# A change to a kernel

A Trainium2 kernel in raw Bass. Each change is traced through the code before it is run; then its result is given, and at the end why.

## The inputs

From the reference program:

~~~python
D_MODEL = 1024
BATCH = 1
SEQ = 256
DEPTH = 2
N_A_LAYERS = DEPTH // 2
N_B_LAYERS = DEPTH - N_A_LAYERS
HEAD_DIM = 64
RWKV_HEADS = D_MODEL // HEAD_DIM
DECAY_LORA = 64
AAA_LORA = 64
GATE_LORA = 160
ATTN_HEADS = D_MODEL // HEAD_DIM
KV_HEADS = 4
GROUP = ATTN_HEADS // KV_HEADS
WINDOW = 128
BLOCK = 128
D_FF = 2816
CONV_WIDTH = 3
RMS_EPS = 1e-6
GN_EPS = 64e-5
NEG_INF = -1e30
N_MIXERS = 2
CHUNK = 128
GMLP_WIDTH = 2 * D_MODEL
GMLP_GROUPS = 8
GMLP_GROUP_DIM = GMLP_WIDTH // GMLP_GROUPS
FOX_HEAD_DIM = 64
FOX_HEADS = D_MODEL // FOX_HEAD_DIM
FOX_WIDTH = FOX_HEADS * FOX_HEAD_DIM
Q_BLOCK = 128
D_FF_2 = 4 * D_MODEL
N_GMLP = (DEPTH + 1) // 2
N_FOX = DEPTH // 2
LN_EPS = 1e-5
_drawn_inputs = setup_inputs
def setup_inputs(seed=0):
    out = dict(first_inputs(seed))
    for name, value in second_inputs(seed + 1).items():
        if name != "x":
            out[name + "_2"] = value
    return out
def setup_inputs(seed=0):
    import zlib
    import numpy as np
    out = dict(_drawn_inputs(seed))
    spreads = {}
    factors = {'w_decay1': 8.0,
     'w_decay2': 8.0,
     'sinks': 5.565,
     'conv_b': 3.408,
     'gmlp_ln_g_2': 8.0,
     'gmlp_ln_b_2': 8.0,
     'fox_q_g_2': 30.947,
     'fox_k_g_2': 33.54,
     'mix_norm_g_2': 5.824,
     'mlp_norm_g_2': 3.805}
    for name, (base, spread) in spreads.items():
        noise = np.random.default_rng([zlib.crc32(name.encode()), seed]).standard_normal(out[name].shape)
        drawn = base * np.exp(spread * noise) if base else spread * noise
        out[name] = __import__('jax').numpy.asarray(drawn.astype(out[name].dtype))
    for name, factor in factors.items():
        out[name] = (out[name] * factor).astype(out[name].dtype)
    return out
~~~

## The kernel

This version passes the check below. Parts that the changes do not touch are left out, as marked.

~~~python
from contextlib import ExitStack
import concourse.bass as bass
from concourse import mybir
ACT = mybir.ActivationFunctionType
ALU = mybir.AluOpType
F32 = mybir.dt.float32
F32R = mybir.dt.float32r
AXX = mybir.AxisListType.X
P = 128
T = 256
NT = T // P
D = 1024
# ... lines 13 to 18 left out
NPG = 2048 // 256
# ... lines 20 to 35 left out
def weight_stream(A):
# ... lines 37 to 73 left out
    phase("gu", [u(gin, 256 * p) for p in range(NPG)])
    phase("gd", [d(A["gmlp_w_out_2"][0], 256 * p) for p in range(NPG)])
# ... lines 76 to 97 left out
def build(nc, A, out):
# ... lines 99 to 105 left out
    with ExitStack() as ctx:
# ... lines 107 to 687 left out
        def _(pe):
# ... lines 689 to 1091 left out
            for g in range(NPG):
# ... lines 1093 to 1095 left out
            mu_, md, HP0 = unit0(at["gu"]), unit0(at["gd"]), 2 * NP1
            vg = S(G_V, 4096).rearrange("p (n c) -> p n c", c=2048)
            wst = S(G_W, 1024).rearrange("p (g t) -> p g t", t=P)
            def gate_up(p):
# ... lines 1100 to 1103 left out
                for j in range(2):
                    u_unit(pe, mu_ + 2 * p + j, bank(4 + p % 4, T, T * j), xn_hi, xn_lo)
# ... lines 1106 to 1116 left out
            def gate_down(q):
                pe.wait_ge(hlo_done, HP0 + q + 1)
                if q == 0:
                    pe.wait_ge(act_done, HP0 + NPG)
                h, l = hid(xm_hi, q % 3), hid(xm_lo, q % 3)
                if q == NPG - 1:
                    d_last_pair(pe, md + 2 * q, h, l, 4)
                    return
                for j in range(2):
                    d_unit(pe, md + 2 * q + j, h[:, j, :], l[:, j, :], q == 0 and j == 0, False, base=4)
            for p in range(NPG - 1):
# ... lines 1128 to 1130 left out
            gate_up(NPG - 1)
            spatial(2)
            spatial(3)
            for q in range(NPG):
                gate_down(q)
                if q + 4 < NPG:
                    spatial(q + 4)
            def mlp(l, split):
                m0, HP0 = unit0(at[f"mlp{l}"]), 2 * NP1 + NPG + l * NP2
# ... lines 1140 to 1215 left out
        def _(act):
            nxt = [0]
            def upto(m):
                while nxt[0] < m:
                    split_hi(act, nxt[0])
                    nxt[0] += 1
# ... lines 1222 to 1458 left out
                    for k in range(5, 9):
                        split_hi(act, u0 + k, i)
                upto(m0 + 7)
                with act.Fori(0, 4) as i:
                    whole(1, i)
                    whole(2, i)
                for q, ends in FFN_TAIL:
                    taps(q)
                    split_all(split_hi, act, m0, ends[0])
                    gelu(q)
                    split_all(split_hi, act, m0, ends[1])
                    hid_hi(q)
                    nxt[0] = split_all(split_hi, act, m0, ends[2])
            conv_ffn(0)
            boundary(2, unit0(at["kvd"]), 1)
            split_x(2, 3, V_KVG, xm_hi)
            split_x(3, 3, V_NORM + 32, xn_hi)
            m = unit0(at["kvd"])
            upto(m + 6)
            act.wait_ge(unit_done, m + 4)
            kdup = S(W_KD, 1024).rearrange("p (n g r c) -> p n g r c", g=4, r=2, c=HD)
            for tok in range(NT):
                k_tok = bank(4 + tok, 256).rearrange("p (g c) -> p g c", c=HD)
                A_(kdup[:, tok, :, :, :], k_tok.unsqueeze(2).to_broadcast([P, 4, 2, HD]), ACT.Copy)\
                    .then_inc(kdup_done, 1)
                A_(S(W_V + 256 * tok, 256), bank(4 + tok, 256, 256), ACT.Copy).then_inc(v_done, 1)
                act.sem_inc(proj_done, 1)
                proj_q[0] += 1
            def swa_keys():
                for b in range(2):
                    act.wait_ge(kt_ps, b + 1)
                    kz = S(W_KZ).rearrange("p (g u t) -> p g u t", u=2, t=T)
                    A_(kz[0:64, 2 * b:2 * b + 2, 0, :], f3(bank(b))[0:64], ACT.Copy).then_inc(kz_done, 1)
            proj("q", f3(S(W_Q)), scale=SCALE, between=swa_keys)
            warm(ACT.Exp)
            def attention(a, name, fox):
                N0, m0 = 16 * a, unit0(at[name])
                st = S(AT_ST, 160).rearrange("p (h k) -> p h k", k=10)
                def half_hi(s):
                    for b in range(2):
                        act.wait_ge(att_ot, 4 * a + 2 * s + b + 1)
                        f = 4 * s + 2 * b
                        A_(xn_hi[:, f:f + 2, :], f3(bank(2 * s + b)), ACT.Copy).then_inc(att_ohi, 1)
                for h in range(H):
                    act.wait_ge(att_nm, N0 + h + 1)
                    pt = att_P(h)
                    if not fox:
                        A_(st[:, h, 8:10], st[:, h, 2:4], ACT.Exp, bias=S(AT_SINK, H)[:, h:h + 1])
                    A_(pt[:, 0:128], pt[:, 0:128], ACT.Exp, bias=st[:, h, 2:3], scale=-1.0,
                       accum_out=st[:, h, 4:5])
                    A_(pt[:, 128:384], pt[:, 128:384], ACT.Exp, bias=st[:, h, 3:4], scale=-1.0,
                       accum_out=st[:, h, 5:6]).then_inc(att_exp, 1)
                    if h == 2:
                        upto(m0 + 3)
                half_hi(0)
                upto(m0 + 4)
                half_hi(1)
                ends(name)
            attention(0, "ao", False)
            boundary(3, unit0(at["ffn1"]), 2, 4, ACT.Gelu_apprx_tanh)
            split_x(4, 4, V_NORM + 48)
            conv_ffn(1)
            boundary(4, unit0(at["gv"]), 3, then=ACT.Gelu_apprx_tanh)
            split_x(5, 5, V_MIX)
            m = unit0(at["gv"])
            vg = S(G_V, 4096).rearrange("p (n c) -> p n c", c=2048)
            for h in range(2):
                upto(m + 8 * h + 11)
                act.wait_ge(unit_done, m + 8 * h + 8)
                for tok in range(NT):
                    A_(vg[:, tok, 1024 * h:1024 * h + 1024], acc(tok, base=4 - 4 * h), ACT.Gelu_apprx_tanh,
                       accum_out=stat[:, 16 + 2 * tok + h:17 + 2 * tok + h]).then_inc(gv_done, 1)
            mu_, md, HP0 = unit0(at["gu"]), unit0(at["gd"]), 2 * NP1
            upto(mu_ + 4)
            act.wait_ge(gvar_done, 1)
            for tok in range(NT):
                A_(S((C_A, G_U + 2048)[tok], 2048), vg[:, tok, :], ACT.Square, bias=stat[:, 20 + tok:21 + tok],
                   accum_out=stat[:, 22 + tok:23 + tok]).then_inc(gsq_done, 1)
                upto(mu_ + 5 + tok)
            act.wait_ge(gsq_done, 2)
# ... lines 1539 to 1545 stand in the diff
                gate_act(q)
            def gate_hi(q):
                act.wait_ge(prod_done, HP0 + q + 1)
                if q >= 3:
                    act.wait_ge(unit_done, md + 2 * q - 4)
                A_(hid(xm_hi, q % 3), S(C_H, 512).rearrange("p (f t) -> p f t", t=T), ACT.Copy).then_inc(hhi_done, 1)
            gate_hi(0)
            gate_act(NPG - 1)
            gate_hi(1)
            for q in range(NPG):
                upto(md + min(2 * q + 5, 2 * NPG + 1))
                if q + 2 < NPG:
                    gate_hi(q + 2)
            def mlp(l):
                m0, HP0 = unit0(at[f"mlp{l}"]), 2 * NP1 + NPG + l * NP2
                def relu(q, i=None):
                    m = m0 + 2 if q == 0 else m0 + 4 * q - (2 if q == NP2 - 1 else 0)
                    act.wait_ge(unit_done, (0 if i is None else 12 * i) + m)
                    if q >= 1 or i is not None:
                        act.wait_ge(prod_done, (0 if i is None else 3 * i) + HP0 + q)
                    A_(S(C_A, 512), bank(4 + q % 3), ACT.Relu).then_inc(act_done, 1)
                def hid_hi(q, i=None):
                    act.wait_ge(prod_done, (0 if i is None else 3 * i) + HP0 + q + 1)
                    if q >= 3 or i is not None:
                        act.wait_ge(unit_done, (0 if i is None else 12 * i) + m0 + 4 * q - 6)
                    A_(hid(xm_hi, q % 3), S(C_H, 512).rearrange("p (f t) -> p f t", t=T), ACT.Copy)\
                        .then_inc(hhi_done, 1)
                def whole(p, i=None):
                    u0 = m0 + 2 + 4 * (p - 1)
                    relu(p - 1, i)
                    hid_hi(p - 1, i)
                    for k in range(3, 7):
                        split_hi(act, u0 + k, i)
                upto(m0 + 5)
                with act.Fori(0, 4) as i:
                    for p in (1, 2, 3):
                        whole(p, i)
                for q, units in MLP_TAIL:
                    relu(q)
                    hid_hi(q)
                    nxt[0] = split_all(split_hi, act, m0, units)
            boundary(5, unit0(at["mlp0"]))
            split_x(6, 6, V_MLP)
            mlp(0)
            boundary(6, unit0(at["fk"]))
            split_x(7, 7, V_MIX + 8)
            mk, mq, mg, mv, mo = (unit0(at[n]) for n in ("fk", "fq", "fg", "fv", "fo"))
            def head_squares(m, base):
                act.wait_ge(unit_done, m + 8)
                for tok in range(NT):
                    A_(S(F_V + D * tok, D), acc(tok, base=base), ACT.Square).then_inc(fsq_done, 1)
            def head_rms(which):
                act.wait_ge(fss_done, 2 * which + 2)
                o = 64 * which
                A_(sm[:, o + 32:o + 64], sm[:, o:o + 32], ACT.Sqrt, bias=epsc[:, 0:1], scale=1.0 / HD)\
                    .then_inc(frms_done, 1)
            def head_half(which, b0, dst, g):
                for b in range(4):
                    act.wait_ge(ft_ps, 4 * which + b + 1)
                    A_(fox_z(dst)[0:64, 2 * b:2 * b + 2, 0, :], f3(bank(b0 + b))[0:64], ACT.Copy, scale=g[0:64, :])\
                        .then_inc(fz_done, 1)
            upto(mk + 8)
            act.wait_ge(flog_ps, 1)
            z, t1 = S(F_T2, T)[0:H, :], S(F_T1, T)[0:H, :]
            bf = S(F_BF, 1)[0:H, :]
            A_(z, bank(0, T)[0:H, :], ACT.Identity, bias=bf)
            A_(t1, bank(0, T)[0:H, :], ACT.Abs, bias=bf).then_inc(flog_ev, 1)
            upto(mq + 2)
            head_squares(mk, 4)
            upto(mq + 4)
            head_rms(0)
            upto(mq + 8)
            act.wait_ge(kz_built, 2)
            head_half(0, 4, F_KZ, col(V_FK))
            upto(mg + 2)
            act.wait_ge(fss_done, 2)
            head_squares(mq, 0)
            upto(mg + 4)
            head_rms(1)
            act.wait_ge(flog_ev, 1)
            step(A_(t1, t1, ACT.Exp, scale=-1.0))
            A_(t1, t1, ACT.Ln, bias=1.0).then_inc(flog_act, 1)
            upto(mg + 8)
            head_half(1, 0, F_QZ, fqs)
            upto(mv + 2)
            act.wait_ge(unit_done, mg + 8)
            for tok in range(NT):
                A_(S(F_G + D * tok, D), acc(tok, base=4), ACT.Sigmoid).then_inc(fgate_done, 1)
            warm(ACT.Exp)
            upto(mo + 2)
            act.wait_ge(unit_done, mv + 8)
# ... lines 1637 to 1643 left out
        def _(dve):
            nxt = [0]
            def upto(m):
                while nxt[0] < m:
                    split_lo(dve, nxt[0])
                    nxt[0] += 1
# ... lines 1650 to 2133 left out
            mu_, md, HP0 = unit0(at["gu"]), unit0(at["gd"]), 2 * NP1
            vg = S(G_V, 4096).rearrange("p (n c) -> p n c", c=2048)
            for tok in range(NT):
                upto(mu_ + 4 + tok)
# ... lines 2138 to 2142 left out
            for tok in range(NT):
                upto(mu_ + 6 + tok)
# ... lines 2145 to 2147 left out
            upto(md + 1)
# ... lines 2149 to 2158 left out
            upto(md + 3)
            gate(1)
            for q in range(NPG):
                upto(md + min(2 * q + 5, 2 * NPG + 1))
                if q + 2 < NPG:
                    gate(q + 2)
            add_out(5, unit0(at["mlp0"]), 4)
            def mlp(l):
                m0, HP0 = unit0(at[f"mlp{l}"]), 2 * NP1 + NPG + l * NP2
# ... lines 2168 to 2267 left out
~~~

## The check

Each version is built for the chip and then run in the instruction-level simulator with its race detector on. The run must end, and the outputs must be finite and agree with the reference within bounds. A version can fail by a data race, a semaphore race, a deadlock, NaN or inf, wrong values, a read of memory that it has not written, or a refusal by the build. The simulator fills memory that was never written with NaN and refuses most reads of bytes that still belong to an earlier tile.

## Change 1, to the kernel above

~~~diff
--- before.py
+++ after.py
@@ -1539,7 +1539,7 @@
             A_(stat[:, 24:26], stat[:, 22:24], ACT.Sqrt, bias=epsc[:, 2:3], scale=1.0 / 2048).then_inc(gstd_done, 1)
             warm(ACT.Gelu_apprx_tanh)
             def gate_act(q):
-                upto(mu_ + 2 * q + 5)
+                upto(mu_ + 2 * q + (5 if q < NPG - 1 else 4))
                 act.wait_ge(unit_done, mu_ + 2 * q + 2)
                 A_(S(G_U + 512 * q, 512), bank(4 + q % 4), ACT.Gelu_apprx_tanh).then_inc(act_done, 1)
             for q in range(NPG - 1):
~~~

### Trace

1. The diff has one hunk, in the ACT program. `gate_act(q)` used `upto(mu_ + 2 * q + 5)` for every q; the last q now uses `+ 4`. It touches the order of ACT's `split_hi` work on the weight units relative to `gate_act(NPG - 1)` and `gate_hi(1)`. No operand, bank, shape or wait line changes.

2. Numbers. `NPG = 2048 // 256` is 8. `u_unit(pe, mu_ + 2 * p + j, ...)` with j in 0..1 gives units mu_ to mu_+15 for "gu". The phase "gd" is declared directly after "gu", so md = mu_+16, its own units being `md + 2 * q + j`. `upto(m)` runs `split_hi` for every index below m and advances `nxt`.

3. ACT by hand.
 - q=0: `upto(mu_+5)`, already passed by the earlier `upto(mu_ + 5 + tok)`, which reaches mu_+6.
 - q=3: `upto(mu_+11)`, unchanged.
 - q=6: `upto(mu_+17)` = `upto(md+1)`, so unit md is split.
 - q=7: formerly `upto(mu_+19)` = `upto(md+3)`, splitting md+1 and md+2. Now `upto(mu_+18)` = `upto(md+2)`, splitting md+1 only.

 Unit md+2 is therefore postponed to the next `upto`, which is `upto(md + min(2 * q + 5, 2 * NPG + 1))` at q=0, that is `upto(md+5)`.

4. Does the wait inside `gate_act(7)` still have its inputs? It is `act.wait_ge(unit_done, mu_ + 16)`, needing units through mu_+15. ACT has split through mu_+17 by then. On the PE side, `gate_up(NPG - 1)` precedes all `gate_down` calls, so that wait asks nothing of md+2. This one closes.

5. What stands between `gate_act(7)` and the postponed split? The order is `gate_act(NPG - 1)`, `gate_hi(1)`, then the loop with `upto(md+5)`. `gate_hi(1)` opens with `act.wait_ge(prod_done, HP0 + 2)`; q=1 is below 3, so it has no `unit_done` wait. ACT thus cannot split md+2 until prod_done reaches HP0+2. The Trainium skill's PSUM page states that ScalarE and VectorE queues are strict FIFO, so a blocked ACT instruction is not overtaken by the later split.

6. Who brings prod_done to HP0+2? The DVE order is `upto(md + 1)`, left-out lines 2149 to 2158, `upto(md + 3)`, `gate(1)`, then the loop. The body of `gate` is left out. The printed use is that `gate_hi(q)` waits for HP0+q+1 and then copies the product in C_H, so `gate(1)` is the producer of the second count. DVE must run `split_lo(md+1)` and `split_lo(md+2)` before `gate(1)`.

7. Can `split_lo(md+2)` run without `split_hi(md+2)`? Both bodies are left out. The printed names and use show a high/low split of one weight unit across ACT and DVE; a low part is the remainder after the high part, which needs the high part written. The counts agree with that reading:
 - ACT reaches `upto(md+1)` in `gate_act(6)`, before `gate_hi(0)`; DVE has `upto(md + 1)` ahead of the lines that must hold the first gate.
 - ACT formerly reached md+3 before `gate_hi(1)`; DVE has `upto(md + 3)` before `gate(1)`.
 - In the loops both use the identical `md + min(2 * q + 5, 2 * NPG + 1)` before `gate_hi(q + 2)` and `gate(q + 2)`.

 After the change only the second pairing is short, by one unit.

8. The cycle follows: ACT in `gate_hi(1)` waits for `gate(1)`; DVE stands at `split_lo(md+2)`, ahead of `gate(1)`, waiting for the high part of md+2; ACT makes that part only in `upto(md+5)`, behind `gate_hi(1)`. Could another engine break it? No printed line gives another engine the split of this unit, and PE only consumes splits. PE can do `gate_down(0)` with units md and md+1, but then needs prod-derived data of q=1 and unit md+2, both downstream of the cycle.

9. Remaining places. `gate_hi(0)` waits for HP0+1, whose producer comes before `upto(md + 3)` on DVE, so ACT passes it. The final loop ends at `upto(md+17)` as before, so the later unit numbering is unchanged. No new memory access or bank use appears, since only the position of one split moves.

10. Forecast: ACT and DVE block each other at unit md+2 on every schedule, because both orders are fixed program order. The one inferred link is that `split_lo` waits for `split_hi` of the same unit, supported by the paired counts in step 7. No race or wrong value can be met before this stop. A deadlock is expected.

Verdict before the run: it deadlocks (chance of passing: 4 in 100).

### Result

The version deadlocked.

~~~text
DeadlockException: Deadlock detected!
simulate(): machine quiescent with 7 timeline(s) still parked — deadlock:
  Core 0: DVE waits for ACT, ACT waits for DVE.
  The program has branches, so an instruction said to be still to come may never run.
  Core 0: DVE is stuck at I-12688 (TensorTensor, kernel.py:398): hi_done (Sem106) is 218 and must be >= 219. ACT I-10392 (Activation, kernel.py:391) would add 1, but comes 2 instructions after I-10389, where ACT is stuck; 109 more instructions would add to it.
  Core 0: ACT is stuck at I-10389 (Activation, kernel.py:1551): prod_done (Sem181) is 23 and must be >= 24. DVE I-12694 (TensorTensor, kernel.py:2156) would add 1, but comes 3 instructions after I-12688, where DVE is stuck; 20 more instructions would add to it.
  Core 0: PL is stuck at I-678 (DMACopy, kernel.py:661): tr_done (Sem128) is 24 and must be >= 28. PE I-6554 (Matmult, kernel.py:702) would add 1, but comes 196 instructions after I-6340, where PE is stuck; 11 more instructions would add to it.
  Core 0: PE is stuck at I-6340 (EventSemaphore, just before kernel.py:408): hlo_done (Sem183) is 23 and must be >= 24. DVE I-12696 (TensorTensor, kernel.py:2029) would add 1, but comes 4 instructions after I-12688, where DVE is stuck; 20 more instructions would add to it.
  Core 0: SP is stuck at I-342 (DMACopy, kernel.py:511): lo_done (Sem107) is 218 and must be >= 220. DVE I-12688 (TensorTensor, kernel.py:398) would add 1, but DVE is stuck at it; 109 more instructions would add to it.
~~~

## Trying a fix

Step 8 found this cycle: DVE at `hi_done` 218 of 219 is `split_lo` of md+2 (likely), ACT at `prod_done` 23 of 24 is `gate_hi(1)`. `split_hi` of md+2 must precede `gate_hi(1)`; placing it after `gate_act(NPG - 1)` keeps the shortened bound.

~~~diff
--- before.py
+++ after.py
@@ -1552,4 +1552,5 @@
             gate_hi(0)
             gate_act(NPG - 1)
+            upto(md + 3)
             gate_hi(1)
             for q in range(NPG):
~~~

ACT now splits md+2 before it waits for the second product, so DVE can pass `upto(md + 3)` and reach `gate(1)`. `gate_act(NPG - 1)` needs only units through mu_+15, split earlier. The order of splits and all counts stay the same. The remaining risk is a left-out wait that makes the last up-projection depend on unit md+2; the printed order, with `gate_up(NPG - 1)` before every `gate_down`, speaks against it. Chance of passing: 94 in 100.

The patched version passed the check.

The run confirms that the cycle is gone with the split of md+2 ahead of `gate_hi(1)`; the patched version was not run on a chip. The patch cures the fault. It keeps the shorter bound ahead of the last `gate_act` and gives up only the postponement past `gate_hi(1)`. The forecast relied on left-out waits not making the last up-projection depend on md+2; the passing run bears that out.

## Why change 1 failed

The deciding rule comes from the queue orders in the code together with the PSUM page of the Trainium skill, by which the ScalarE and VectorE queues are strict FIFO: work queued behind a blocked wait cannot supply what that wait needs. A chip would therefore hang too (not run).

Before the change, the bound `mu_ + 2 * q + 5` at q = 7 was `md + 3`, the same bound that DVE has before `gate(1)`. ACT thus made every high part that DVE consumed there before it waited in `gate_hi(1)`.

The trace in hindsight. Steps 3, 5, 6 and 7 decided it and hold: one unit fewer in `upto`, `gate_hi(1)` in front of the postponed split, and DVE needing that split before `gate(1)`.

Steps 6 and 7 rested on left-out bodies: `gate`, `split_lo` and `split_hi`. The result bears their reading out: DVE I-12688 waits for `hi_done` from ACT, and DVE I-12694 raises `prod_done`. Step 10 is wrong to call the wait of `split_lo` on `split_hi` the one inferred link: that `gate(1)` raises `prod_done` was inferred as well, in step 6. Step 9's pass through `gate_hi(0)` fits `prod_done` at 23. Step 8's remark that PE first clears `gate_down(0)` fits PE stopping short of `hlo_done` 24. The patched version, with only the split moved ahead of `gate_hi(1)`, passed, which agrees with step 4: the last `gate_act` needs nothing of md+2.

To carry over. When a change lets one engine run less far ahead with units that another engine consumes, count, before each of its waits, the units that the other engine must consume before it gives the signal waited for; one such unit left behind the wait closes a cycle.
